# Two-layer transformer with latent, forgetting and sparse attention, cross-attention and MLP

A Trainium2 kernel in Tile, and a series of changes to it. Each change is traced through the code, then its result is given.

The kernel streams the weights of two layers through `raw` tiles, splits each into a high and a low F32R part with ScalarE and VectorE, and multiplies by three products per operand pair in `mm3`. The mixer of each layer runs MLA attention, attention with a forget gate, and a sparse attention with compressed keys. Scores go to PSUM tiles of tag `S`, are softened with a bias and each row's maximum in `probs`, are transposed through tag `T` and weighed into tag `O`. Intermediates live in 13 slots of tag `pg` and 6 of tag `hp`; a tile takes its slot at its first write and gives it back after its last access. Semaphores generated from the tile accesses order the engines.

## The inputs

The reference program's inputs, by name, type and shape:

~~~text
x: float32 [1, 256, 1024]
mem: float32 [1, 256, 1024]
w_in: float32 [2, 1024, 2620]
cmp_pe: float32 [2, 2, 32, 64]
cmp_w1: float32 [2, 2, 2048, 128]
cmp_w2: float32 [2, 2, 128, 64]
t5_table: float32 [32, 8]
mla_q_norm: float32 [2, 384]
mla_w_uq: float32 [2, 384, 384]
mla_kv_norm: float32 [2, 128]
mla_w_ukv: float32 [2, 128, 512]
fox_b_f: float32 [2, 4]
w_gate: float32 [2, 1024, 3072]
w_br_nsa: float32 [2, 512, 1024]
w_br_mla: float32 [2, 256, 1024]
w_br_fox: float32 [2, 256, 1024]
w_mix_out: float32 [2, 1024, 1024]
xa_w_q: float32 [2, 1024, 256]
xa_w_kv: float32 [2, 1024, 512]
xa_w_o: float32 [2, 256, 1024]
mlp_w_up: float32 [2, 1024, 4096]
mlp_w_down: float32 [2, 4096, 1024]
ln_g: float32 [2, 3, 1024]
ln_b: float32 [2, 3, 1024]
~~~

## The kernel

This version passes the check below. Parts that the changes do not touch are left out, as marked.

~~~python
import math
from contextlib import ExitStack
import numpy as np
import concourse.bass as bass
import concourse.tile as tile
from concourse import mybir
F32 = mybir.dt.float32
F32R = mybir.dt.float32r
AF = mybir.ActivationFunctionType
OP = mybir.AluOpType
AX = mybir.AxisListType
PSUM = bass.MemoryType.PSUM
S = 256
D = 1024
L = 2
P = 128
KT = D // P
NFF = 32
NEG = -1e30
ALPHA = (2 * L) ** 0.25
HP = 1
SPL = 512
RAW = 5
WP = 6
RW = 528
RW0 = 271
WW = 400
SIZES = (512, 128, 128, 128, 128, 128, 128, 24, 384, 128, 32, 256, 256, 256, 4)
OFF = np.concatenate([[0], np.cumsum(SIZES)])
# ... lines 30 to 43 left out
def f_units(w, cols):
    k = w.shape[0] // P
    out = []
    for c in cols:
        sub = w[:, c] if not isinstance(c, slice) else w[:, c]
        out.append(sub.reshape(k, P, P).transpose(1, 0, 2).reshape(P, k * P))
    return out
def t_units(w, per):
    k = w.shape[0] // P
    a = w.reshape(k // per, per, P, w.shape[1]).transpose(0, 2, 1, 3)
    return [u.reshape(P, -1) for u in a]
def layer_units(w, l):
# ... lines 56 to 88 left out
    brn = w["w_br_nsa"][l].reshape(2, 4, 64, 8, P).transpose(3, 0, 2, 1, 4).reshape(8, P, 4 * P)
    u["brn"] = [np.concatenate([brn[2 * j], brn[2 * j + 1]], 1) for j in range(4)]
    wm = w["w_mix_out"][l]
    u["mix"] = t_units(wm[:, :512], 2) + t_units(wm[:, 512:], 2)
    wkv = w["xa_w_kv"][l]
    u["xk"] = f_units(wkv, [slice(0, 128), slice(128, 256)])
    u["xv"] = t_units(wkv[:, 256:], 4)
    u["xq"] = t_units(w["xa_w_q"][l], 4)
    u["xo"] = t_units(w["xa_w_o"][l], 1)
    u["ut"] = t_units(w["mlp_w_up"][l][:, :512], 2)
    u["up"] = f_units(w["mlp_w_up"][l], [slice(128 * j, 128 * j + 128) for j in range(4, NFF)])
    u["dn"] = t_units(w["mlp_w_down"][l], 1)
    return u
def lay_out(inputs):
    w = {k: np.asarray(v) for k, v in inputs.items()}
    stream = []
    for l in range(L):
        u = {k: list(v) for k, v in layer_units(w, l).items()}
        for name, n in stream_groups():
            stream += [u[name].pop(0).ravel() for _ in range(n)]
        assert all(not v for v in u.values())
    a = {"wst": np.concatenate(stream)}
    x = w["x"][0]
    a["xtok"] = x.reshape(2, P, D).transpose(1, 0, 2)
    a["xT"] = x.T.reshape(KT, P, S).transpose(1, 0, 2)
    w2 = w["cmp_w2"]
    a["w2"] = np.concatenate([w2[:, 0], w2[:, 0], w2[:, 1]], -1)
    pe = w["cmp_pe"].reshape(L, 2, 16, 2, 64).transpose(0, 4, 1, 3, 2)
    a["pe"] = np.concatenate([pe, pe], 1)
    a["nrm"] = np.concatenate([w["mla_q_norm"].reshape(L, 3, P).transpose(0, 2, 1),
                               w["mla_kv_norm"].reshape(L, P, 1)], 2)
    a["bf"] = w["fox_b_f"]
# ... lines 121 to 123 left out
    a.update(shape_consts())
    return {k: np.ascontiguousarray(v) for k, v in a.items()}
def shape_consts():
    f = np.float32
    c = {}
    n = np.arange(S)
    nf = np.maximum(n, 1).astype(f)
    large = 16 + (np.log(nf / f(16)) / f(math.log(8.0)) * f(16)).astype(np.int32)
    bucket = np.where(n < 16, n, np.minimum(large, 31))
    oh = np.zeros((33, RW), f)
    for i in range(RW):
        oh[bucket[i - RW0] if 0 <= i - RW0 < S else 32, i] = 1
    c["oh"] = oh
    pos = np.arange(S, dtype=f)
    inv = (f(10000.0) ** (-np.arange(16, dtype=f) / f(16))).astype(f)
    ang = (pos[:, None] * inv[None, :]).astype(f)
    cos, sin = np.cos(ang).astype(f).T, np.sin(ang).astype(f).T
    c["rope"] = np.concatenate([cos, cos, -sin, sin], 0).astype(f)
    k = np.arange(P)
    ident = np.eye(P, dtype=f)
    tri = np.concatenate([(k[:, None] <= k[None, :]).astype(f), np.ones((P, P), f)], 1)
    mask = np.concatenate([np.zeros((P, P), f), np.where(k[None, :] <= k[:, None], 0, NEG).astype(f)], 1)
    valid = np.stack([(k >= 31).astype(f), np.ones(P, f)], 1)
    bd = ((k[:, None] % 64) // 16 == np.arange(4)[None, :]).astype(f)
    c["cst"] = np.concatenate([ident, tri, mask, valid, bd], 1).astype(f)
    return c
K_ID, K_TRI, K_MASK, K_VAL, K_BD, K_END = 0, 128, 384, 640, 642, 646
class Halves:
    def __init__(self, tiles):
        self.tiles = tiles
    def __getitem__(self, i):
        return self.tiles[i[1] // 4][:, i[1] % 4, i[2]]
def r(ap):
    return ap.bitcast(F32)
class Kernel:
    def __init__(self, tc, a, out, scratch):
        self.tc, self.nc, self.a, self.out, self.scr = tc, tc.nc, a, out, scratch
        self.groups = [(l, n, k) for l in range(L) for n, k in stream_groups()]
        self.offs = np.concatenate([[0], np.cumsum([k for _, _, k in self.groups])])
        self.loaded, self.split = {}, {}
        self.gi = 0
    def load(self, i):
        if i >= len(self.groups) or i in self.loaded:
            return
        n = self.groups[i][2]
        src = self.a["wst"]
        self.loaded[i] = []
        for k in range(n):
            t = self.raw.tile([P, 1024], F32, name="raw", tag="raw")
            self.nc.sync.dma_start(t, bass.AP(
                tensor=src.tensor, offset=src.offset + (int(self.offs[i]) + k) * P * 1024, ap=[[1024, P], [1, 1024]]))
            self.loaded[i].append(t)
    def split_group(self, i):
        if i >= len(self.groups) or i in self.split:
            return
        self.load(i)
        res = []
        for src in self.loaded[i]:
            if self.groups[i][1] in self.IN_PAGES:
                hi, lo = self.page([P, 1024], F32R, "phi"), self.page([P, 1024], F32R, "plo")
            else:
                hi = self.wp.tile([P, 1024], F32R, name="whi", tag="whi")
                lo = self.wp.tile([P, 1024], F32R, name="wlo", tag="wlo")
            for c in range(0, 1024, SPL):
                h = hi[:, c:c + SPL]
                self.nc.scalar.activation(h, src[:, c:c + SPL], AF.Copy)
                self.nc.vector.tensor_sub(lo[:, c:c + SPL], src[:, c:c + SPL], r(h))
            if self.groups[i][1] == "mem":
                hi, lo = (v.rearrange("p (k t) -> p k t", k=4) for v in (hi, lo))
            res.append((hi, lo))
        self.split[i] = res
    AHEAD_LOAD = 4
    IN_PAGES = ("ut", "t1", "mem")
    AHEAD_SPLIT = 1
    def take(self, name, ahead=None):
        i = self.gi
        assert self.groups[i][1] == name, (self.groups[i], name)
        for j in range(i, i + self.AHEAD_LOAD + 1):
            self.load(j)
        n = self.AHEAD_SPLIT if ahead is None else ahead
        for j in range(i, len(self.groups)):
            paged = self.groups[j][1] in self.IN_PAGES and ahead is None
            if j > i and not paged:
                n -= 1
                if n < 0:
                    break
            self.split_group(j)
        self.gi += 1
        return self.split[i]
    def bank(self, tag, shape):
        return self.ps.tile(shape, F32, name=tag, tag=tag)
    def mm3(self, out, pairs, first=True, last=True):
        mm = self.nc.tensor.matmul
        n = len(pairs)
        for ps, (i, j) in enumerate(((0, 0), (1, 0), (0, 1))):
            for k, (a, b) in enumerate(pairs):
                mm(out, a[i], b[j], start=first and ps == 0 and k == 0,
                   stop=last and ps == 2 and k == n - 1)
    def f_tile(self, out, unit, xT, kt=KT, off=0, cols=P):
        self.mm3(out, [(tuple(u[:, off + k * P:off + k * P + cols] for u in unit),
                        tuple(x[:, k, :] for x in xT)) for k in range(kt)])
    def f_pair(self, name, xT):
        ps = self.bank("mm", [P, 2, S])
        for i, u in enumerate(self.take(name)):
            self.f_tile(ps[:, i, :], u, xT)
        return ps
    def to_hilo(self, hi, lo, src, scale=None):
        nc = self.nc
        if scale is None:
            nc.scalar.activation(hi, src, AF.Copy)
            nc.vector.tensor_sub(lo, src, r(hi))
        else:
            nc.scalar.activation(hi, src, AF.Copy, scale=scale)
            nc.vector.scalar_tensor_tensor(lo, src, scale, r(hi), op0=OP.mult, op1=OP.subtract)
    def page(self, shape, dt, name):
        return self.pg.tile(shape, dt, name=name, tag="pg")
    def half(self, shape, dt, name):
        return self.pg.tile(shape, dt, name=name, tag="hp", bufs=self.NHALF)
    NPAGE = 13
    NHALF = 6
    def first_loads(self):
        nc, c, a = self.nc, self.consts, self.a
        self.xhi = c.tile([P, KT, S], F32R, name="xhi")
        self.xlo = c.tile([P, KT, S], F32R, name="xlo")
# ... lines 248 to 256 left out
        self.mhalf = c.tile([P, 1], F32, name="mhalf")
        nc.vector.memset(self.mhalf, -0.5)
        self.load(2)
        self.cst = c.tile([P, K_END], F32, name="cst")
# ... lines 261 to 264 left out
        self.rope_k = c.tile([P, S], F32, name="ropek")
        nc.sync.dma_start(self.rope_k, bass.AP(tensor=a["rope"].tensor, offset=a["rope"].offset, ap=[[0, 2], [S, 64], [1, S]]))
    def bias_tables(self):
        nc, c, a = self.nc, self.consts, self.a
        oh = self.page([33, RW], F32, "oh")
        nc.sync.dma_start(oh, a["oh"])
        t5 = c.tile([33, 8], F32, name="t5")
        nc.sync.dma_start(t5[0:32], a["t5"])
        nc.vector.memset(t5[32:33], NEG)
        rs = self.page([8, RW], F32, "rs")
        for i in range(2):
            ps = self.bank("S", [P, 512])
            nc.tensor.matmul(ps[0:8, 0:264], t5, oh[:, 264 * i:264 * i + 264], start=True, stop=True)
            nc.scalar.activation(rs[:, 264 * i:264 * i + 264], ps[0:8, 0:264], AF.Copy)
        nc.sync.dma_start(self.scr, rs)
    def bias_tables2(self):
        nc, c, a = self.nc, self.consts, self.a
        self.biasq = c.tile([P, 8, S], F32, name="biasq")
        self.biasc = c.tile([P, 2, 8, 16], F32, name="biasc")
# ... lines 284 to 287 left out
            def back(first, *ap):
                return bass.AP(tensor=wk.tensor, offset=wk.offset + first, ap=[list(wk.ap[0])] + [list(v) for v in ap])
# ... lines 290 to 292 left out
        self.xtok = c.tile([P, 2, D], F32, name="xtok")
        nc.sync.dma_start(self.xtok, a["xtok"])
    def layer_consts(self, l):
        nc, a, s = self.nc, self.a, self.small
        self.nrm = s.tile([P, 4], F32, name="nrm", tag="nrm")
        nc.sync.dma_start(self.nrm, a["nrm"][l])
        self.bf = s.tile([P, 4], F32, name="bfox", tag="bfox")
        b = a["bf"]
        nc.sync.dma_start(self.bf, bass.AP(tensor=b.tensor, offset=b.offset + 4 * l, ap=[[0, P], [1, 4]]))
        self.pe = s.tile([P, 2, 2, 16], F32, name="pe", tag="pe")
        nc.sync.dma_start(self.pe, a["pe"][l])
        self.w2 = s.tile([P, 192], F32, name="w2", tag="w2")
        nc.sync.dma_start(self.w2, a["w2"][l])
    def ln_consts(self, l, i):
        nc = self.nc
        res = []
        for n in ("lng", "lnb"):
            t = self.page([P, D], F32, n)
            s = self.a[n]
            nc.sync.dma_start(t, bass.AP(tensor=s.tensor, offset=s.offset + (3 * l + i) * D, ap=[[0, P], [1, D]]))
            res.append(t)
        return res
    def layer_norm(self, *args, **kw):
        with self.tc.high_priority(offset=HP):
            self.layer_norm_(*args, **kw)
    def layer_norm_(self, tb, accs, gb, final=False):
        nc, s = self.nc, self.small
        x = self.xtok[:, tb, :]
        mv = s.tile([P, 8], F32, name="mv", tag="mv", bufs=2)
# ... lines 322 to 344 left out
    def probs(self, p_ap, s_ap, bias, sums, nmax):
        nc = self.nc
        t = self.sp.tile([P, 256], F32, name="sb", tag="sb")
        n = s_ap.shape[-1]
        nc.vector.tensor_tensor_reduce(out=t[:, :n], in0=s_ap, in1=bias, scale=-1.0, scalar=3e38,
                                       op0=OP.add, op1=OP.min, accum_out=nmax)
        nc.scalar.activation(p_ap, t[:, :n], AF.Exp, bias=nmax, scale=-1.0, accum_out=sums)
    def attend4(self, qk, bias, v, kbs, o):
        self.weigh(self.soften(qk, bias, kbs), v, kbs, o)
    def soften(self, qk, bias, kbs):
        nc = self.nc
        nk = P * len(kbs)
        sm = self.small.tile([P, 4], F32, name="sm", tag="sm", bufs=4)
        nm = self.small.tile([P, 4], F32, name="nm", tag="nm", bufs=4)
        ptiles = []
        for j in range(2):
            ps = self.bank("S", [P, 2, S])
            pt = self.pp.tile([P, 2, S], F32, name="P", tag="P", bufs=5)
# ... lines 363 to 374 left out
        rc = self.small.tile([P, 4], F32, name="rc", tag="rc", bufs=4)
# ... lines 376 to 380 left out
    def weigh(self, ptiles, v, kbs, o):
        nc = self.nc
        pTs = []
        for kb in kbs:
# ... lines 385 to 387 left out
            pT = self.pp.tile([P, 4, P], F32, name="PT", tag="PT")
            nc.scalar.activation(pT, tp, AF.Copy)
            pTs.append(pT)
        for h in range(4):
            for kb in kbs:
                nc.tensor.matmul(o[64 * (h % 2):64 * (h % 2) + 64, h // 2, :], v(kb, h), pTs[kb][:, h, :],
                                 start=kb == kbs[0], stop=kb == kbs[-1])
    def t_chunk(self, us, acc, x, per, n, tb_outer=True):
        order = [(tb, k) for tb in range(2) for k in range(len(us))]
        if not tb_outer:
            order.sort(key=lambda t: t[1])
        for tb, k in order:
            self.mm3(acc[tb], [(tuple(y[:, per * k + i, tb * P:(tb + 1) * P] for y in x),
                                tuple(z[:, n * i:n * i + n] for z in us[k])) for i in range(per)],
                     first=k == 0, last=k == len(us) - 1)
    def mixer(self, l):
# ... lines 404 to 406 left out
        if l == 0:
            us = self.take("t1", ahead=0) + self.take("t1", ahead=0)
        else:
            us = self.take("t1") + self.take("t1")
        self.t_chunk(us, acc, x, 2, 512, tb_outer=l > 0)
        self.layer_consts(l)
        ccn = self.page([P, 2, 512], F32, "ccn")
        ss = s.tile([P, 2, 2], F32, name="ss", tag="ss")
        rs = s.tile([P, 2, 2], F32, name="rs2", tag="rs2")
        sq = self.half([P, 512], F32, "sq")
        for tb in range(2):
            nc.scalar.activation(sq[:, :384], acc[tb][:, :384], AF.Square, scale=384.0 ** -0.5, accum_out=ss[:, tb, 0:1])
            nc.scalar.activation(sq[:, 384:], acc[tb][:, 384:], AF.Square, scale=128.0 ** -0.5, accum_out=ss[:, tb, 1:2])
            nc.vector.tensor_scalar(ss[:, tb, :], ss[:, tb, :], 1e-6, None, op0=OP.add)
            nc.gpsimd.tensor_tensor(rs[:, tb, :], ss[:, tb, :], self.mhalf.to_broadcast([P, 2]), op=OP.pow)
            nc.vector.tensor_scalar(ccn[:, tb, :384], acc[tb][:, :384], rs[:, tb, 0:1], None, op0=OP.mult)
            nc.vector.tensor_scalar(ccn[:, tb, 384:], acc[tb][:, 384:], rs[:, tb, 1:2], None, op0=OP.mult)
        ps = self.bank("mm", [P, 512])
        self.f_tile(ps[:, :S], self.take("misc")[0], x)
        msc = self.sp.tile([28, S], F32, name="msc", tag="msc", bufs=1)
        nc.vector.tensor_copy(msc, ps[0:28, :S])
        kro = self.half([P, 2, S], F32, "kro")
        nc.vector.tensor_mul(kro[64:96, 0, :], ps[64:96, :S], self.rope_k[64:96, :])
        nc.vector.tensor_mul(kro[64:96, 1, :], ps[96:128, :S], self.rope_k[96:128, :])
        mq = self.page([96, 4, S], F32, "mq")
        mk = self.page([96, 4, S], F32, "mk")
        nc.vector.tensor_add(mk[64:96, 0, :], kro[64:96, 0, :], kro[64:96, 1, :])
        nc.vector.tensor_copy(mk[64:96, 1:4, :], mk[64:96, 0:1, :].to_broadcast([32, 3, S]))
        chi = self.page([P, 4, S], F32R, "chi")
        clo = self.page([P, 4, S], F32R, "clo")
        for i in range(2):
            tp = self.bank("T", [P, 2, S])
            for k in range(2):
                for tb in range(2):
                    nc.tensor.transpose(tp[:, k, tb * P:(tb + 1) * P], ccn[:, tb, (2 * i + k) * P:(2 * i + k + 1) * P], self.ident)
            for k in range(2):
                kk = 2 * i + k
                w = self.nrm[:, kk:kk + 1]
                nc.scalar.activation(chi[:, kk, :], tp[:, k, :], AF.Copy, scale=w)
                nc.vector.scalar_tensor_tensor(clo[:, kk, :], tp[:, k, :], w, r(chi[:, kk, :]), op0=OP.mult, op1=OP.subtract)
        c = (chi, clo)
        if l == 0:
            self.bias_tables()
        fq = self.page([66, 4, S], F32, "fq")
        fk = self.page([66, 4, S], F32, "fk")
        for t, sc in ((fq, 0.125), (fk, 1.0)):
            nc.gpsimd.memset(t[64:66], 1.0)
            ps = self.f_pair("fq" if t is fq else "fk", x)
            for i in range(2):
                nc.scalar.activation(t[0:64, i:4:2, :], ps[64 * i:64 * i + 64], AF.Copy, scale=sc)
        tp = self.bank("T", [P, 2, 64])
        for tb in range(2):
            nc.tensor.transpose(tp[:, tb, :28], msc[:, tb * P:(tb + 1) * P], self.ident[0:28, 0:28])
        gt = s.tile([P, 2, 8, 3], F32, name="gt", tag="gt")
        nc.scalar.activation(gt, tp[:, :, 0:24].rearrange("p t (h b) -> p t h b", b=3), AF.Tanh, scale=0.5)
        nc.vector.tensor_scalar(gt, gt, 1.0, 0.5, op0=OP.add, op1=OP.mult)
        for tb in range(2):
            nc.vector.tensor_scalar(gt[:, tb, :, 0], gt[:, tb, :, 0], self.cst[:, K_VAL + tb:K_VAL + tb + 1], None, op0=OP.mult)
        z = s.tile([P, 8, 8], F32, name="z", tag="z")
        zz, na, uu, t2, q2, acs, nlf = [z[:, i, :] for i in range(7)]
        nc.vector.tensor_tensor(zz.rearrange("p (t h) -> p t h", t=2), tp[:, :, 24:28],
                                self.bf[:, None, :].to_broadcast([P, 2, 4]), op=OP.add)
        nc.vector.tensor_scalar(na, zz, -1.0, None, op0=OP.mult)
        nc.vector.tensor_tensor(uu, zz, na, op=OP.min)
        nc.scalar.activation(uu, uu, AF.Exp)
        nc.vector.tensor_scalar(t2, uu, 2.0, None, op0=OP.add)
        nc.vector.reciprocal(t2, t2)
        nc.vector.tensor_mul(t2, t2, uu)
        nc.vector.tensor_mul(q2, t2, t2)
        nc.vector.tensor_scalar(acs, q2, 2.0 / 15, 2.0 / 13, op0=OP.mult, op1=OP.add)
        for k in (11, 9, 7, 5, 3, 1):
            nc.vector.tensor_mul(acs, acs, q2)
            nc.vector.tensor_scalar(acs, acs, 2.0 / k, None, op0=OP.add)
        nc.vector.tensor_mul(acs, acs, t2)
        nc.vector.tensor_scalar(na, na, 0.0, None, op0=OP.max)
        nc.vector.tensor_add(nlf, na, acs)
        acc = [self.bank("mm", [P, 512]) for _ in range(2)]
        us = self.take("t2") + self.take("t2")
        self.t_chunk(us, acc, x, 2, 512)
        nv = self.page([P, 2, 2, 2, 2, 64], F32R, "nv")
        fv = self.half([P, 2, 256], F32, "fv")
        for tb in range(2):
            src = acc[tb][:, 0:256].rearrange("p (b g d) -> p b g d", b=2, g=2)
            self.to_hilo(nv[:, tb, :, :, 0, :], nv[:, tb, :, :, 1, :], src)
            nc.scalar.activation(fv[:, tb, :], acc[tb][:, 256:512], AF.Copy)
        tq = self.bank("T", [P, 2, 4])
        nc.tensor.matmul(tq[:, 0, :], self.tri[:, :P], nlf[:, 0:4], start=True, stop=True)
        nc.tensor.matmul(tq[:, 1, :], self.tri[:, P:], nlf[:, 0:4], start=True, stop=False)
        nc.tensor.matmul(tq[:, 1, :], self.tri[:, :P], nlf[:, 4:8], start=False, stop=True)
        cq = s.tile([P, 8], F32, name="cq", tag="cq")
        nc.vector.tensor_copy(cq, tq.rearrange("p t h -> p (t h)"))
        tk = self.bank("T", [8, P])
        nc.tensor.transpose(tk, cq, self.ident)
        cr = s.tile([8, 2, P], F32, name="cr", tag="cr")
        nc.scalar.activation(cr[:, 0, :], tk, AF.Copy)
        nc.scalar.activation(cr[:, 1, :], tk, AF.Copy, scale=-1.0)
        for i, t in enumerate((fk, fq)):
            row = t[64 + i:65 + i]
            for tb in range(2):
                nc.sync.dma_start(row[:, :, tb * P:(tb + 1) * P], cr[4 * tb:4 * tb + 4, i, :])
        uu_ = self.take("uq")
        def wcol(off, n):
            return tuple(t[:, off % 1024:off % 1024 + n] for t in uu_[off // 1024])
        qs = 96.0 ** -0.5
        for j in range(2):
            ps = self.bank("mm", [P, 2, S])
            for i in range(2):
                h = 2 * j + i
                self.mm3(ps[:, i, :], [(wcol((k * 4 + h) * P, P), tuple(y[:, k, :] for y in c)) for k in range(3)])
            nc.scalar.activation(mq[0:64, 2 * j:2 * j + 2, :], ps[0:64], AF.Copy, scale=qs)
            qro = self.page([P, 2, 2, S], F32, "qro")
            nc.vector.scalar_tensor_tensor(qro[64:96, 0], ps[64:96], qs, self.rope_k[64:96, None, :].to_broadcast([32, 2, S]),
                                           op0=OP.mult, op1=OP.mult)
            nc.vector.scalar_tensor_tensor(qro[64:96, 1], ps[96:128], qs, self.rope_k[96:128, None, :].to_broadcast([32, 2, S]),
                                           op0=OP.mult, op1=OP.mult)
            nc.vector.tensor_add(mq[64:96, 2 * j:2 * j + 2, :], qro[64:96, 0], qro[64:96, 1])
        ckv = tuple(y[:, 3, :] for y in c)
        for j in range(2):
            ps = self.bank("mm", [P, 2, S])
            for i in range(2):
                h = 2 * j + i
                self.mm3(ps[0:64, i, :], [(wcol(1536 + 64 * h, 64), ckv)])
            nc.scalar.activation(mk[0:64, 2 * j:2 * j + 2, :], ps[0:64], AF.Copy)
        mv = self.half([P, 2, 256], F32, "mv")
        ps = self.bank("mm", [P, 2, 256])
        for tb in range(2):
            self.mm3(ps[:, tb, :], [(tuple(y[:, 3, tb * P:(tb + 1) * P] for y in c), wcol(1792, 256))])
        nc.scalar.activation(mv, ps, AF.Copy)
        ofm_hi = self.page([P, 2, 2, S], F32R, "ofmhi")
        ofm_lo = self.page([P, 2, 2, S], F32R, "ofmlo")
        def attend(i, q, k, v, qb):
            def qk(ps, h):
                nc.tensor.matmul(ps, q[:, h, qb * P:(qb + 1) * P], k[:, h, :ps.shape[-1]], start=True, stop=True)
            mb = self.cmask[:, P:] if qb == 0 else self.cmask
            o = self.bank("O", [P, 2, P])
            self.attend4(qk, lambda h: mb, lambda kb, h: v[:, kb, 64 * h:64 * h + 64], list(range(qb + 1)), o)
            t = slice(qb * P, (qb + 1) * P)
            self.to_hilo(ofm_hi[:, i, :, t], ofm_lo[:, i, :, t], o)
        def mla(qb):
            attend(0, mq, mk, mv, qb)
        def fox(qb):
            attend(1, fq, fk, fv, qb)
        ofm = (ofm_hi, ofm_lo)
        nq = [self.page([P, 2, 2, S], F32R, f"nq{i}") for i in range(2)]
        for i in range(2):
            ps = self.f_pair("nq", x)
            fox(i)
            for g in range(2):
                a, b = slice(64 * g, 64 * g + 64), slice(64 - 64 * g, 128 - 64 * g)
                nc.scalar.activation(nq[i][a, :, g, :], ps[a], AF.Copy, scale=0.125)
                nc.vector.scalar_tensor_tensor(nq[i][b, :, g, :], ps[a], 0.125, r(nq[i][a, :, g, :]), op0=OP.mult, op1=OP.subtract)
        nkh = self.page([P, 2, 2, S], F32R, "nkh")
        nkl = self.half([P, 2, S], F32R, "nkl")
        ps = self.f_pair("nk", x)
        mla(0)
        for g in range(2):
            a, b = slice(64 * g, 64 * g + 64), slice(64 - 64 * g, 128 - 64 * g)
            nc.scalar.activation(nkh[a, g], ps[a], AF.Copy)
            nc.scalar.activation(nkh[b, g], ps[a], AF.Copy)
            nc.vector.tensor_sub(nkl[a], ps[a], r(nkh[a, g]))
        def nq_of(g, j, qb):
            return nq[j // 2][:, j % 2, g, qb * P:(qb + 1) * P]
        ps = self.f_pair("ncv", x)
        mla(1)
        xw = self.page([P, 2, 16, 2, 16], F32, "xw")
        xc = [self.page([P, 8, 2, 2, 32], F32R, "xc") for _ in range(2)]
        nc.gpsimd.memset(xw[:, :, :, :, 15:16], 0.0)
        for i in range(2):
            for g in range(2):
                for par in range(2):
                    src = ps[64 * g:64 * g + 64, i, :]
                    src = bass.AP(tensor=src.tensor, offset=src.offset + par, ap=[list(src.ap[0]), [2, 16], [16, 15]])
                    pe = self.pe[64 * g:64 * g + 64, i, par, :]
                    nc.vector.tensor_tensor(xw[64 * par:64 * par + 64, i, :, g, 0:15], src,
                                            pe[:, :, None].to_broadcast([64, 16, 15]), op=OP.add)
            for j in range(2):
                self.to_hilo(xc[j][:, :, i, 0, :], xc[j][:, :, i, 1, :], xw[:, i, 8 * j:8 * j + 8].rearrange("p k g c -> p k (g c)"))
        kbh = self.half([P, 2, 4, 64], F32R, "kbh")
        kbl = self.half([P, 2, 4, 64], F32R, "kbl")
        def kblk(t, g):
            return bass.AP(tensor=t.tensor, offset=t.offset + 256 * g, ap=[list(t.ap[0]), [80, 4], [1, 16]])
        for t in (kbh, kbl):
            nc.gpsimd.memset(r(t), 0.0)
        us = self.take("w1") + self.take("w1")
        ps = self.bank("T", [P, 2, P])
# ... lines 592 to 595 left out
        hs = s.tile([64, 4, P], F32, name="hs", tag="hs")
        hh, h2, h3, h4 = [hs[:, k, :] for k in range(4)]
        for i in range(2):
            ii = slice(32 * i, 32 * i + 32)
            nc.scalar.activation(h2[ii], ps[64 * i + 32:64 * i + 64, i, :], AF.Copy)
            nc.vector.tensor_add(hh[ii], ps[64 * i:64 * i + 32, i, :], h2[ii])
        nc.vector.tensor_mul(h2, hh, hh)
        nc.vector.tensor_scalar(h2, h2, 0.044715, 1.0, op0=OP.mult, op1=OP.add)
        nc.vector.tensor_mul(h2, h2, hh)
        nc.scalar.activation(h3, h2, AF.Tanh, scale=math.sqrt(2.0 / math.pi))
        nc.vector.scalar_tensor_tensor(h4, h3, 1.0, hh, op0=OP.add, op1=OP.mult)
        tp = self.bank("T", [P, 64])
        nc.tensor.transpose(tp, h4, self.ident[0:64, 0:64])
        geT = s.tile([P, 64], F32, name="geT", tag="geT")
        nc.vector.tensor_copy(geT, tp)
        ge = [geT[:, 0:32], geT[:, 32:64]]
        ps = self.bank("T", [P, 512])
        nc.tensor.matmul(ps[:, 0:32], self.w2[:, 0:128], ge[0], start=True, stop=True)
        for g in range(2):
            gp = slice(64 * g, 64 * g + 64)
            src = ps[:, None, 16 * g:16 * g + 16].to_broadcast([P, 4, 16])
            nc.scalar.activation(kblk(kbh, g), src, AF.Copy, scale=0.5)
            nc.vector.scalar_tensor_tensor(kblk(kbl[gp], g), src[gp], 0.5, r(kblk(kbh[gp], g)), op0=OP.mult, op1=OP.subtract)
        ps = self.bank("T", [P, 512])
        gdm = s.tile([P, 2, 4, 16], F32, name="gdm", tag="gdm")
        nc.vector.tensor_copy(gdm, ge[1].rearrange("p (g c) -> p g c", g=2)[:, :, None, :].to_broadcast([P, 2, 4, 16]))
        nc.tensor.matmul(ps[:, 0:64], gdm.rearrange("p g h c -> p (g h c)"), self.w2[:, 128:192], start=True, stop=True)
        vbd = s.tile([P, 4, 64], F32, name="vbd", tag="vbd")
        for j in range(4):
            nc.vector.tensor_scalar(vbd[:, j, :], ps[:, 0:64], self.cst[:, K_BD + j:K_BD + j + 1], 0.5, op0=OP.mult, op1=OP.mult)
        if l == 0:
            self.bias_tables2()
        pc = self.sp.tile([P, 16, 16], F32, name="pc", tag="pc", bufs=1)
        mc = s.tile([P, 16], F32, name="mc", tag="mc")
        ps = self.bank("S", [P, 2, S])
        for g in range(2):
            for j in range(4):
                nc.tensor.matmul(ps[0:64, g, :], kbh[:, g, j, :], nq[j // 2][:, j % 2, g, :], start=j == 0, stop=False)
            for j in range(4):
                nc.tensor.matmul(ps[0:64, g, :], kbl[:, g, j, :], nq[j // 2][:, j % 2, g, :], start=False, stop=j == 3)
        sT = self.half([64, 2, S], F32, "sT")
        nc.scalar.activation(sT, ps[0:64], AF.Copy)
        tp = self.bank("T", [P, 2, 2, 64])
        for qb in range(2):
            for g in range(2):
                nc.tensor.transpose(tp[:, qb, g, :], sT[:, g, qb * P:(qb + 1) * P], self.ident[0:64, 0:64])
        nc.vector.tensor_add(pc.rearrange("p h c -> p (h c)"), tp.rearrange("p q g n -> p (q g n)"),
                             self.biasc.rearrange("p q h c -> p (q h c)"))
        nc.vector.tensor_reduce(out=mc, in_=pc, axis=AX.X, op=OP.max)
        nc.vector.tensor_sub(pc, pc, mc[:, :, None].to_broadcast([P, 16, 16]))
        nc.scalar.activation(pc, pc, AF.Exp)
        nc.vector.tensor_reduce(out=mc, in_=pc, axis=AX.X, op=OP.add)
        nc.vector.reciprocal(mc, mc)
        nc.vector.tensor_mul(mc, mc, gt.rearrange("p t h b -> p (t h) b")[:, :, 0])
        nc.vector.tensor_mul(pc, pc, mc[:, :, None].to_broadcast([P, 16, 16]))
        tp = self.bank("T", [P, 2, P])
        for qb in range(2):
            nc.tensor.transpose(tp[:, qb, :], pc[:, 8 * qb:8 * qb + 8, :].rearrange("p h c -> p (h c)"), self.ident)
        pcT = self.sp.tile([P, 2, P], F32, name="pcT", tag="pcT", bufs=1)
        nc.scalar.activation(pcT, tp, AF.Copy)
        on_hi = self.page([P, 4, S], F32R, "onhi")
        on_lo = self.page([P, 4, S], F32R, "onlo")
        oraws = {}
        def nsa(qb, g):
            nkey = P * (qb + 1)
            if g == 0:
                oraws[qb] = self.half([P, 4, P], F32, "oraw")
            oraw = oraws[qb]
            gp = slice(64 * g, 64 * g + 64)
            o = self.bank("O", [P, 4, P])
            sm = s.tile([P, 4, 2], F32, name="sm2", tag="sm2", bufs=2)
            nm = s.tile([P, 4, 2], F32, name="nm2", tag="nm2", bufs=2)
            pts = []
            for j in range(4):
                h = 4 * g + j
                ps = self.bank("S", [P, 2, S])
                pt = self.pp.tile([P, 2, S], F32, name="P", tag="P", bufs=5)
                q = nq_of(g, j, qb)
                nc.tensor.matmul(ps[:, :, :nkey], q, nkh[:, g, :, :nkey], start=True, stop=False)
                nc.tensor.matmul(ps[:, :, :nkey], q[gp], nkl[gp, :, :nkey], start=False, stop=True)
                for b in range(2):
                    self.probs(pt[:, b, :nkey], ps[:, b, :nkey], self.biasq[:, h, S - nkey:], sm[:, j, b:b + 1], nm[:, j, b:b + 1])
                pts.append(pt)
            rc = s.tile([P, 4, 2], F32, name="rc2", tag="rc2", bufs=2)
            nc.vector.reciprocal(rc, sm)
            nc.vector.tensor_mul(rc, rc, gt[:, qb, 4 * g:4 * g + 4, 1:3])
            for j in range(4):
                for b in range(2):
                    pa = pts[j][:, b, :nkey]
                    nc.vector.tensor_scalar(pa, pa, rc[:, j, b:b + 1], None, op0=OP.mult)
            for b in range(2):
                for kb in range(qb + 1):
                    tp = self.bank("T", [P, 4, P])
                    for j in range(4):
                        nc.tensor.transpose(tp[:, j, :], pts[j][:, b, kb * P:(kb + 1) * P], self.ident)
                    ph = self.pp.tile([P, 4, P], F32R, name="PT", tag="PT")
                    pl = self.pp.tile([P, 4, P], F32R, name="PL", tag="PL")
                    self.to_hilo(ph, pl, tp)
                    v = nv[:, kb, b, g].rearrange("p z d -> p (z d)")
                    nc.tensor.matmul(o, v, ph, start=b == 0 and kb == 0, stop=False, skip_group_check=True)
# ... lines 696 to 707 left out
        for jp in range(4):
            th = []
            for i in range(2):
                ps = self.f_pair("gmf", x)
                t = self.sp.tile([P, 2, S], F32, name="tg", tag="tg", bufs=3)
# ... lines 713 to 754 left out
    def cross(self, l):
# ... lines 756 to 766 left out
        for tb in range(2):
            qt = self.half([P, 256], F32, "qt")
            with self.tc.high_priority(offset=HP):
# ... lines 770 to 773 left out
                nc.scalar.activation(qx[:, tb], tp, AF.Copy)
            def qk(ps, h):
                p = slice(64 * (h % 2), 64 * (h % 2) + 64)
                nc.tensor.matmul(ps, qx[p, tb, h // 2, :], kx[p, h // 2, :], start=True, stop=True)
# ... lines 778 to 786 left out
        def out_proj(qb):
            acc = []
            for ch in range(2):
                acc.append(self.bank("mm" if qb == 0 else "S", [P, 512]))
                self.mm3(acc[ch], [(tuple(heads[qb][:, z, k, :] for z in range(2)),
                                    tuple(t[:, 512 * ch:512 * ch + 512] for t in us[k])) for k in range(2)])
            accs.append(acc)
# ... lines 794 to 805 left out
    def mlp(self, l):
# ... lines 807 to 814 left out
        for tb in range(2):
            t = self.sp.tile([P, 512], F32, name="tg", tag="tg", bufs=3)
# ... lines 817 to 825 left out
        def down(pairs):
            us = [u for p in pairs for u in self.take("dn")]
            if len(pairs) == 1:
                order = [(tb, ch, i) for i in range(2) for tb in range(2) for ch in range(2)]
            else:
                order = [(tb, ch, i) for tb in range(2) for ch in range(2) for i in range(2 * len(pairs))]
            for tb, ch, i in order:
                p, k = pairs[i // 2], i % 2
                self.mm3(acc[tb][ch], [(tuple(y[:, k, tb * P:(tb + 1) * P] for y in hs[p]),
                                        tuple(t[:, 512 * ch:512 * ch + 512] for t in us[i]))],
                         first=p == 0 and k == 0, last=p == 15 and k == 1)
        for p in range(2, 16):
            ps = self.f_pair("up", x)
            t = self.sp.tile([P, 2, S], F32, name="tg", tag="tg", bufs=3)
# ... lines 840 to 847 left out
    def run(self):
        tc = self.tc
        with ExitStack() as es:
            en = es.enter_context
            self.consts = en(tc.tile_pool(name="consts", bufs=1))
            self.small = en(tc.tile_pool(name="small", bufs=1))
            self.raw = en(tc.tile_pool(name="raw", bufs=RAW))
            self.wp = en(tc.tile_pool(name="wp", bufs=WP))
            self.pg = en(tc.tile_pool(name="pg", bufs=self.NPAGE))
            self.sp = en(tc.tile_pool(name="sp", bufs=3))
            self.pp = en(tc.tile_pool(name="pp", bufs=2))
            self.ps = en(tc.tile_pool(name="ps", bufs=2, space=PSUM))
# ... lines 860 to 864 left out
def build(nc, arrays):
    aps = {k: nc.dram_tensor(f"in_{k}_dram", v.shape, F32, kind="ExternalInput").ap() for k, v in arrays.items()}
    out = nc.dram_tensor("out_0_dram", (1, S, D), F32, kind="ExternalOutput").ap()
    scr = nc.dram_tensor("bias_scratch", (8, RW), F32, kind="Internal").ap()
    with tile.TileContext(nc) as tc:
        Kernel(tc, aps, out[0], scr).run()
def kernel(**inputs):
    import concourse.bacc as bacc
    from concourse.bass_utils import run_bass_kernel_spmd
    arrays = lay_out(inputs)
    nc = bacc.Bacc("TRN2", target_bir_lowering=False, num_devices=1)
    build(nc, arrays)
    res = run_bass_kernel_spmd(nc, [{f"in_{k}_dram": v for k, v in arrays.items()}], core_ids=[0])
    return res.results[0]["out_0_dram"]
~~~

## The check

Each version is built for the chip and then run in the instruction-level simulator with its race detector on. The run must end, and the outputs must be finite and agree with the reference within bounds. A version can fail by a data race (a PSUM bank conflict among them), a semaphore race, a deadlock, NaN or inf, wrong values, a read of memory that it has not written, or a refusal by the build. The simulator fills memory that was never written with NaN and refuses most reads of bytes that still belong to an earlier tile. Tile gives a tile its slot at its first write; tiles of one tag take their slots in the order in which the code first writes them, while other ready work may be reordered; a deadlock over slots is found when the kernel is built.

## Change 1, to the kernel above

~~~diff
--- before.py
+++ after.py
@@ -493,17 +493,20 @@
         nc.tensor.matmul(tq[:, 0, :], self.tri[:, :P], nlf[:, 0:4], start=True, stop=True)
         nc.tensor.matmul(tq[:, 1, :], self.tri[:, P:], nlf[:, 0:4], start=True, stop=False)
         nc.tensor.matmul(tq[:, 1, :], self.tri[:, :P], nlf[:, 4:8], start=False, stop=True)
-        cq = s.tile([P, 8], F32, name="cq", tag="cq")
-        nc.vector.tensor_copy(cq, tq.rearrange("p t h -> p (t h)"))
-        tk = self.bank("T", [8, P])
-        nc.tensor.transpose(tk, cq, self.ident)
-        cr = s.tile([8, 2, P], F32, name="cr", tag="cr")
-        nc.scalar.activation(cr[:, 0, :], tk, AF.Copy)
-        nc.scalar.activation(cr[:, 1, :], tk, AF.Copy, scale=-1.0)
-        for i, t in enumerate((fk, fq)):
-            row = t[64 + i:65 + i]
-            for tb in range(2):
-                nc.sync.dma_start(row[:, :, tb * P:(tb + 1) * P], cr[4 * tb:4 * tb + 4, i, :])
+        cq = s.tile([P, 2, 4], F32, name="cq", tag="cq")
+        nc.vector.tensor_copy(cq, tq)
+        fb1 = self.page([P, 4, S], F32, "fb1")
+        fb0 = self.half([P, 4, P], F32, "fb0")
+        for j in range(2):
+            tk = self.bank("T", [P, 2, S])
+            for i in range(2):
+                h = 2 * j + i
+                nc.tensor.matmul(tk[:, i, :], nlf[:, h:h + 1].to_broadcast([P, P]), self.tri, start=True, stop=False)
+                nc.tensor.matmul(tk[:, i, P:], nlf[:, 4 + h:5 + h].to_broadcast([P, P]), self.tri[:, :P], start=False, stop=True)
+            for i in range(2):
+                h = 2 * j + i
+                nc.vector.scalar_tensor_tensor(fb1[:, h, :], tk[:, i, :], cq[:, 1, h:h + 1], self.cmask, op0=OP.subtract, op1=OP.add)
+                nc.vector.scalar_tensor_tensor(fb0[:, h, :], tk[:, i, :P], cq[:, 0, h:h + 1], self.cmask[:, P:], op0=OP.subtract, op1=OP.add)
         uu_ = self.take("uq")
         def wcol(off, n):
             return tuple(t[:, off % 1024:off % 1024 + n] for t in uu_[off // 1024])
~~~

The change replaces the `cr` rows sent by DMA into partitions 64 and 65 of `fk` and `fq` with bias tiles `fb1` and `fb0`, computed by matmuls on `nlf` and combined with `self.cmask`. Two things are to be checked: whether the `pg` and `hp` slots suffice for `fb1` and `fb0`, and whether the scores that `fox` softens through `attend` include the decay bias.

When `fb1` is first written, the printed pages with a reader still ahead are `mk`, `chi`, `clo`, `fq`, `fk` and `nv`; `mq` takes its slot only in the later `uq` loop. `fb1` is therefore the seventh of `NPAGE = 13`. In tag `hp`, `sq` and `kro` are finished and `fv` is live, so `fb0` is the second of `NHALF = 6`. The slots suffice.

`fox` calls `attend(1, fq, fk, fv, qb)`, and `attend` passes `lambda h: mb`, where `mb` is `self.cmask` or `self.cmask[:, P:]`. No line reads `fb1` or `fb0`. The decay used to enter through the contraction: row 64 of `fk` held the cumulative sum C and row 65 of `fq` held -C, each against a row of ones.

With those DMAs gone, rows 64 and 65 of both tiles keep the 1.0 of `nc.gpsimd.memset(t[64:66], 1.0)`. The 66-row product then adds 1·1 + 1·1 = 2 to every score, which the softmax cancels. The term C_k - C_q is absent, earlier keys are not damped, and the output is wrong.

Verdict: it gives wrong values.

Result: the version gave wrong values.

~~~text
output 0 (1, 256, 1024): relative error 1.119e-01 (under 2e-2 is asked for); farthest at (0, 232, 889): 2.72294545173645 for 0.7944276928901672
~~~

## Change 2, to the kernel above

This one passes the check and is taken as given; a later change starts from it.

~~~diff
--- before.py
+++ after.py
@@ -632,7 +632,7 @@
             for j in range(4):
                 nc.tensor.matmul(ps[0:64, g, :], kbh[:, g, j, :], nq[j // 2][:, j % 2, g, :], start=j == 0, stop=False)
             for j in range(4):
-                nc.tensor.matmul(ps[0:64, g, :], kbl[:, g, j, :], nq[j // 2][:, j % 2, g, :], start=False, stop=j == 3)
+                nc.tensor.matmul(ps[0:64, g, :], kbl[gp, g, j, :], nq[j // 2][gp, j % 2, g, :], start=False, stop=j == 3)
         sT = self.half([64, 2, S], F32, "sT")
         nc.scalar.activation(sT, ps[0:64], AF.Copy)
         tp = self.bank("T", [P, 2, 2, 64])
~~~

## Change 3, on top of change 2

~~~diff
--- before.py
+++ after.py
@@ -447,13 +447,9 @@
         c = (chi, clo)
         if l == 0:
             self.bias_tables()
-        fq = self.page([66, 4, S], F32, "fq")
-        fk = self.page([66, 4, S], F32, "fk")
-        for t, sc in ((fq, 0.125), (fk, 1.0)):
-            nc.gpsimd.memset(t[64:66], 1.0)
-            ps = self.f_pair("fq" if t is fq else "fk", x)
-            for i in range(2):
-                nc.scalar.activation(t[0:64, i:4:2, :], ps[64 * i:64 * i + 64], AF.Copy, scale=sc)
+        fqk = self.page([P, 2, 2, S], F32, "fqk")
+        nc.scalar.activation(fqk[:, 0], self.f_pair("fq", x), AF.Copy, scale=0.125)
+        nc.scalar.activation(fqk[:, 1], self.f_pair("fk", x), AF.Copy)
         tp = self.bank("T", [P, 2, 64])
         for tb in range(2):
             nc.tensor.transpose(tp[:, tb, :28], msc[:, tb * P:(tb + 1) * P], self.ident[0:28, 0:28])
@@ -493,17 +489,20 @@
         nc.tensor.matmul(tq[:, 0, :], self.tri[:, :P], nlf[:, 0:4], start=True, stop=True)
         nc.tensor.matmul(tq[:, 1, :], self.tri[:, P:], nlf[:, 0:4], start=True, stop=False)
         nc.tensor.matmul(tq[:, 1, :], self.tri[:, :P], nlf[:, 4:8], start=False, stop=True)
-        cq = s.tile([P, 8], F32, name="cq", tag="cq")
-        nc.vector.tensor_copy(cq, tq.rearrange("p t h -> p (t h)"))
-        tk = self.bank("T", [8, P])
-        nc.tensor.transpose(tk, cq, self.ident)
-        cr = s.tile([8, 2, P], F32, name="cr", tag="cr")
-        nc.scalar.activation(cr[:, 0, :], tk, AF.Copy)
-        nc.scalar.activation(cr[:, 1, :], tk, AF.Copy, scale=-1.0)
-        for i, t in enumerate((fk, fq)):
-            row = t[64 + i:65 + i]
-            for tb in range(2):
-                nc.sync.dma_start(row[:, :, tb * P:(tb + 1) * P], cr[4 * tb:4 * tb + 4, i, :])
+        cq = s.tile([P, 2, 4], F32, name="cq", tag="cq")
+        nc.vector.tensor_copy(cq, tq)
+        fb1 = self.page([P, 4, S], F32, "fb1")
+        fb0 = self.half([P, 4, P], F32, "fb0")
+        for j in range(2):
+            tk = self.bank("T", [P, 2, S])
+            for i in range(2):
+                h = 2 * j + i
+                nc.tensor.matmul(tk[:, i, :], nlf[:, h:h + 1].to_broadcast([P, P]), self.tri, start=True, stop=False)
+                nc.tensor.matmul(tk[:, i, P:], nlf[:, 4 + h:5 + h].to_broadcast([P, P]), self.tri[:, :P], start=False, stop=True)
+            for i in range(2):
+                h = 2 * j + i
+                nc.vector.scalar_tensor_tensor(fb1[:, h, :], tk[:, i, :], cq[:, 1, h:h + 1], self.cmask, op0=OP.subtract, op1=OP.add)
+                nc.vector.scalar_tensor_tensor(fb0[:, h, :], tk[:, i, :P], cq[:, 0, h:h + 1], self.cmask[:, P:], op0=OP.subtract, op1=OP.add)
         uu_ = self.take("uq")
         def wcol(off, n):
             return tuple(t[:, off % 1024:off % 1024 + n] for t in uu_[off // 1024])
@@ -534,18 +533,27 @@
         nc.scalar.activation(mv, ps, AF.Copy)
         ofm_hi = self.page([P, 2, 2, S], F32R, "ofmhi")
         ofm_lo = self.page([P, 2, 2, S], F32R, "ofmlo")
-        def attend(i, q, k, v, qb):
-            def qk(ps, h):
-                nc.tensor.matmul(ps, q[:, h, qb * P:(qb + 1) * P], k[:, h, :ps.shape[-1]], start=True, stop=True)
+        def fox_qk(qb):
+            def f(ps, h):
+                p = slice(64 * (h % 2), 64 * (h % 2) + 64)
+                nc.tensor.matmul(ps, fqk[p, 0, h // 2, qb * P:(qb + 1) * P], fqk[p, 1, h // 2, :ps.shape[-1]], start=True, stop=True)
+            return f
+        def mla_qk(qb):
+            def f(ps, h):
+                nc.tensor.matmul(ps, mq[:, h, qb * P:(qb + 1) * P], mk[:, h, :ps.shape[-1]], start=True, stop=True)
+            return f
+        def fox(qb):
+            fb = (lambda h: fb0[:, h, :]) if qb == 0 else (lambda h: fb1[:, h, :])
+            o = self.bank("O", [P, 2, P])
+            self.attend4(fox_qk(qb), fb, lambda kb, h: fv[:, kb, 64 * h:64 * h + 64], list(range(qb + 1)), o)
+            t = slice(qb * P, (qb + 1) * P)
+            self.to_hilo(ofm_hi[:, 1, :, t], ofm_lo[:, 1, :, t], o)
+        def mla(qb):
             mb = self.cmask[:, P:] if qb == 0 else self.cmask
             o = self.bank("O", [P, 2, P])
-            self.attend4(qk, lambda h: mb, lambda kb, h: v[:, kb, 64 * h:64 * h + 64], list(range(qb + 1)), o)
+            self.attend4(mla_qk(qb), lambda h: mb, lambda kb, h: mv[:, kb, 64 * h:64 * h + 64], list(range(qb + 1)), o)
             t = slice(qb * P, (qb + 1) * P)
-            self.to_hilo(ofm_hi[:, i, :, t], ofm_lo[:, i, :, t], o)
-        def mla(qb):
-            attend(0, mq, mk, mv, qb)
-        def fox(qb):
-            attend(1, fq, fk, fv, qb)
+            self.to_hilo(ofm_hi[:, 0, :, t], ofm_lo[:, 0, :, t], o)
         ofm = (ofm_hi, ofm_lo)
         nq = [self.page([P, 2, 2, S], F32R, f"nq{i}") for i in range(2)]
         for i in range(2):
@@ -612,10 +620,7 @@
         ps = self.bank("T", [P, 512])
         nc.tensor.matmul(ps[:, 0:32], self.w2[:, 0:128], ge[0], start=True, stop=True)
         for g in range(2):
-            gp = slice(64 * g, 64 * g + 64)
-            src = ps[:, None, 16 * g:16 * g + 16].to_broadcast([P, 4, 16])
-            nc.scalar.activation(kblk(kbh, g), src, AF.Copy, scale=0.5)
-            nc.vector.scalar_tensor_tensor(kblk(kbl[gp], g), src[gp], 0.5, r(kblk(kbh[gp], g)), op0=OP.mult, op1=OP.subtract)
+            self.to_hilo(kblk(kbh, g), kblk(kbl, g), ps[:, None, 16 * g:16 * g + 16].to_broadcast([P, 4, 16]), scale=0.5)
         ps = self.bank("T", [P, 512])
         gdm = s.tile([P, 2, 4, 16], F32, name="gdm", tag="gdm")
         nc.vector.tensor_copy(gdm, ge[1].rearrange("p (g c) -> p g c", g=2)[:, :, None, :].to_broadcast([P, 2, 4, 16]))
@@ -629,6 +634,7 @@
         mc = s.tile([P, 16], F32, name="mc", tag="mc")
         ps = self.bank("S", [P, 2, S])
         for g in range(2):
+            gp = slice(64 * g, 64 * g + 64)
             for j in range(4):
                 nc.tensor.matmul(ps[0:64, g, :], kbh[:, g, j, :], nq[j // 2][:, j % 2, g, :], start=j == 0, stop=False)
             for j in range(4):
~~~

The change packs `fq` and `fk` into `fqk`, supplies the forget bias through `fb1` and `fb0`, fills `kbl` with `to_hilo` on all partitions, and sets `gp` inside the compressed-score loop. Two things are to be checked: whether `gp` selects group `g`'s high rows of `nq` for each `kbl` matmul, and whether the `pg` and `hp` slots can serve `fqk`, `fb1` and `fb0` in their new write order.

`nq[i][a, :, g, :]` with `a` equal to partitions 64g to 64g + 63 holds the high part. The loop's own `gp` is that range, so each `kbl` matmul multiplies the low key by group `g`'s high query. The selection is right. In tag `pg`, `fqk` and `fb1` take two slots, as `fq` and `fk` did; in `hp`, `fv`, `fb0` and `mv` make three of six. The slots hold.

What decides is where those matmuls run. Their 64-row operands start at SBUF partition 0 for `g` = 0 and at 64 for `g` = 1, which are two row tiles. Both write `ps[0:64, g, :]`, and `ps` is 2 × 256 × 4 = 2048 bytes, one PSUM bank.

The Trainium skill's page "PSUM — Partial Sum Buffer" says that different row tiles must not write one bank and quadrant together and that software must order them; disjoint columns do not help. Between the `j` = 3 matmul of `g` = 0 and the `j` = 0 matmul of `g` = 1 stand four full-height `kbh` matmuls, and no wait on PE itself. The two writes to the bank are unordered, a data race.

Verdict: it fails with a data race.

Result: the version failed with a data race.

~~~text
PsumBankConflict: PSUM bank conflict (core 0): PE WRITE(S_1295) and the earlier PE WRITE(S_1295) both use PSUM bank 4, partitions 0-31, and nothing orders them: the earlier instruction is PE instruction #688 and engine PE is only synchronized with PE instructions through #679. PSUM collision: two Tensor Engine matmuls from different row tiles (stationary operands at SBUF partitions 0 and 64, tiling mode 64x128) write the same PSUM bank quadrant (partitions 0-63 and 0-63) without ordering. The PE array runs different row tiles of one tiling mode concurrently; on trn2 this is NRT error 1004 (PSUM_COLLISION) at 4 or more fp32 columns per matmul and silently wrong sums at 1-2 columns. Order the two with a semaphore wait, or put them on different banks. (neuron-cc's scheduler fences such pairs, in a pass concourse does not run; Tile serializes the accesses to each PSUM bank.)
[cut]
~~~

## Change 4, to the kernel above

~~~diff
--- before.py
+++ after.py
@@ -612,10 +612,7 @@
         ps = self.bank("T", [P, 512])
         nc.tensor.matmul(ps[:, 0:32], self.w2[:, 0:128], ge[0], start=True, stop=True)
         for g in range(2):
-            gp = slice(64 * g, 64 * g + 64)
-            src = ps[:, None, 16 * g:16 * g + 16].to_broadcast([P, 4, 16])
-            nc.scalar.activation(kblk(kbh, g), src, AF.Copy, scale=0.5)
-            nc.vector.scalar_tensor_tensor(kblk(kbl[gp], g), src[gp], 0.5, r(kblk(kbh[gp], g)), op0=OP.mult, op1=OP.subtract)
+            self.to_hilo(kblk(kbh, g), kblk(kbl, g), ps[:, None, 16 * g:16 * g + 16].to_broadcast([P, 4, 16]), scale=0.5)
         ps = self.bank("T", [P, 512])
         gdm = s.tile([P, 2, 4, 16], F32, name="gdm", tag="gdm")
         nc.vector.tensor_copy(gdm, ge[1].rearrange("p (g c) -> p g c", g=2)[:, :, None, :].to_broadcast([P, 2, 4, 16]))
~~~

The change writes `kbh` and `kbl` with one `to_hilo` call per group, so `kbl` is filled on all 128 partitions instead of only `gp`. Two things are to be checked: whether both partition halves of `ps` hold the same compressed keys, and whether the full-height `kbl` matmuls against `nq` sum only terms that belong to the score.

`a["w2"]` joins `w2[:, 0]` twice before `w2[:, 1]`, so columns 0 to 63 and 64 to 127 of `self.w2` are equal. The matmul with `self.w2[:, 0:128]` as its first operand puts one column of weights on each output partition. Rows 0 to 63 and 64 to 127 of `ps[:, 0:32]` therefore hold the same compressed keys, and `to_hilo` leaves the same high part kh and low part kl in both halves.

For group `g`, `nq` holds the high query qh on partitions 64g to 64g + 63 and its remainder ql on the other 64. The full-height `kbh` matmuls sum kh·qh + kh·ql. The full-height `kbl` matmuls now sum kl·qh + kl·ql. All four are products of (kh + kl)(qh + ql), the full score; the added one is the smallest.

Outside the `kblk` diagonal both tiles keep the zeros of `nc.gpsimd.memset(r(t), 0.0)`, so heads do not mix. The removed `gp` has no later printed reader: `nsa` assigns its own, and the score loop uses `:`. The scores stay right.

Verdict: it passes the check.

Result: the version passed the check.

## Change 5, to the kernel above

This one passes the check and is taken as given; later changes start from it.

~~~diff
--- before.py
+++ after.py
@@ -447,13 +447,9 @@
         c = (chi, clo)
         if l == 0:
             self.bias_tables()
-        fq = self.page([66, 4, S], F32, "fq")
-        fk = self.page([66, 4, S], F32, "fk")
-        for t, sc in ((fq, 0.125), (fk, 1.0)):
-            nc.gpsimd.memset(t[64:66], 1.0)
-            ps = self.f_pair("fq" if t is fq else "fk", x)
-            for i in range(2):
-                nc.scalar.activation(t[0:64, i:4:2, :], ps[64 * i:64 * i + 64], AF.Copy, scale=sc)
+        fqk = self.page([P, 2, 2, S], F32, "fqk")
+        nc.scalar.activation(fqk[:, 0], self.f_pair("fq", x), AF.Copy, scale=0.125)
+        nc.scalar.activation(fqk[:, 1], self.f_pair("fk", x), AF.Copy)
         tp = self.bank("T", [P, 2, 64])
         for tb in range(2):
             nc.tensor.transpose(tp[:, tb, :28], msc[:, tb * P:(tb + 1) * P], self.ident[0:28, 0:28])
@@ -493,17 +489,20 @@
         nc.tensor.matmul(tq[:, 0, :], self.tri[:, :P], nlf[:, 0:4], start=True, stop=True)
         nc.tensor.matmul(tq[:, 1, :], self.tri[:, P:], nlf[:, 0:4], start=True, stop=False)
         nc.tensor.matmul(tq[:, 1, :], self.tri[:, :P], nlf[:, 4:8], start=False, stop=True)
-        cq = s.tile([P, 8], F32, name="cq", tag="cq")
-        nc.vector.tensor_copy(cq, tq.rearrange("p t h -> p (t h)"))
-        tk = self.bank("T", [8, P])
-        nc.tensor.transpose(tk, cq, self.ident)
-        cr = s.tile([8, 2, P], F32, name="cr", tag="cr")
-        nc.scalar.activation(cr[:, 0, :], tk, AF.Copy)
-        nc.scalar.activation(cr[:, 1, :], tk, AF.Copy, scale=-1.0)
-        for i, t in enumerate((fk, fq)):
-            row = t[64 + i:65 + i]
-            for tb in range(2):
-                nc.sync.dma_start(row[:, :, tb * P:(tb + 1) * P], cr[4 * tb:4 * tb + 4, i, :])
+        cq = s.tile([P, 2, 4], F32, name="cq", tag="cq")
+        nc.vector.tensor_copy(cq, tq)
+        fb1 = self.page([P, 4, S], F32, "fb1")
+        fb0 = self.half([P, 4, P], F32, "fb0")
+        for j in range(2):
+            tk = self.bank("T", [P, 2, S])
+            for i in range(2):
+                h = 2 * j + i
+                nc.tensor.matmul(tk[:, i, :], nlf[:, h:h + 1].to_broadcast([P, P]), self.tri, start=True, stop=False)
+                nc.tensor.matmul(tk[:, i, P:], nlf[:, 4 + h:5 + h].to_broadcast([P, P]), self.tri[:, :P], start=False, stop=True)
+            for i in range(2):
+                h = 2 * j + i
+                nc.vector.scalar_tensor_tensor(fb1[:, h, :], tk[:, i, :], cq[:, 1, h:h + 1], self.cmask, op0=OP.subtract, op1=OP.add)
+                nc.vector.scalar_tensor_tensor(fb0[:, h, :], tk[:, i, :P], cq[:, 0, h:h + 1], self.cmask[:, P:], op0=OP.subtract, op1=OP.add)
         uu_ = self.take("uq")
         def wcol(off, n):
             return tuple(t[:, off % 1024:off % 1024 + n] for t in uu_[off // 1024])
@@ -534,18 +533,27 @@
         nc.scalar.activation(mv, ps, AF.Copy)
         ofm_hi = self.page([P, 2, 2, S], F32R, "ofmhi")
         ofm_lo = self.page([P, 2, 2, S], F32R, "ofmlo")
-        def attend(i, q, k, v, qb):
-            def qk(ps, h):
-                nc.tensor.matmul(ps, q[:, h, qb * P:(qb + 1) * P], k[:, h, :ps.shape[-1]], start=True, stop=True)
+        def fox_qk(qb):
+            def f(ps, h):
+                p = slice(64 * (h % 2), 64 * (h % 2) + 64)
+                nc.tensor.matmul(ps, fqk[p, 0, h // 2, qb * P:(qb + 1) * P], fqk[p, 1, h // 2, :ps.shape[-1]], start=True, stop=True)
+            return f
+        def mla_qk(qb):
+            def f(ps, h):
+                nc.tensor.matmul(ps, mq[:, h, qb * P:(qb + 1) * P], mk[:, h, :ps.shape[-1]], start=True, stop=True)
+            return f
+        def fox(qb):
+            fb = (lambda h: fb0[:, h, :]) if qb == 0 else (lambda h: fb1[:, h, :])
+            o = self.bank("O", [P, 2, P])
+            self.attend4(fox_qk(qb), fb, lambda kb, h: fv[:, kb, 64 * h:64 * h + 64], list(range(qb + 1)), o)
+            t = slice(qb * P, (qb + 1) * P)
+            self.to_hilo(ofm_hi[:, 1, :, t], ofm_lo[:, 1, :, t], o)
+        def mla(qb):
             mb = self.cmask[:, P:] if qb == 0 else self.cmask
             o = self.bank("O", [P, 2, P])
-            self.attend4(qk, lambda h: mb, lambda kb, h: v[:, kb, 64 * h:64 * h + 64], list(range(qb + 1)), o)
+            self.attend4(mla_qk(qb), lambda h: mb, lambda kb, h: mv[:, kb, 64 * h:64 * h + 64], list(range(qb + 1)), o)
             t = slice(qb * P, (qb + 1) * P)
-            self.to_hilo(ofm_hi[:, i, :, t], ofm_lo[:, i, :, t], o)
-        def mla(qb):
-            attend(0, mq, mk, mv, qb)
-        def fox(qb):
-            attend(1, fq, fk, fv, qb)
+            self.to_hilo(ofm_hi[:, 0, :, t], ofm_lo[:, 0, :, t], o)
         ofm = (ofm_hi, ofm_lo)
         nq = [self.page([P, 2, 2, S], F32R, f"nq{i}") for i in range(2)]
         for i in range(2):
@@ -629,6 +637,7 @@
         mc = s.tile([P, 16], F32, name="mc", tag="mc")
         ps = self.bank("S", [P, 2, S])
         for g in range(2):
+            gp = slice(64 * g, 64 * g + 64)
             for j in range(4):
                 nc.tensor.matmul(ps[0:64, g, :], kbh[:, g, j, :], nq[j // 2][:, j % 2, g, :], start=j == 0, stop=False)
             for j in range(4):
~~~

## Change 6, on top of change 5

~~~diff
--- before.py
+++ after.py
@@ -620,10 +620,7 @@
         ps = self.bank("T", [P, 512])
         nc.tensor.matmul(ps[:, 0:32], self.w2[:, 0:128], ge[0], start=True, stop=True)
         for g in range(2):
-            gp = slice(64 * g, 64 * g + 64)
-            src = ps[:, None, 16 * g:16 * g + 16].to_broadcast([P, 4, 16])
-            nc.scalar.activation(kblk(kbh, g), src, AF.Copy, scale=0.5)
-            nc.vector.scalar_tensor_tensor(kblk(kbl[gp], g), src[gp], 0.5, r(kblk(kbh[gp], g)), op0=OP.mult, op1=OP.subtract)
+            self.to_hilo(kblk(kbh, g), kblk(kbl, g), ps[:, None, 16 * g:16 * g + 16].to_broadcast([P, 4, 16]), scale=0.5)
         ps = self.bank("T", [P, 512])
         gdm = s.tile([P, 2, 4, 16], F32, name="gdm", tag="gdm")
         nc.vector.tensor_copy(gdm, ge[1].rearrange("p (g c) -> p g c", g=2)[:, :, None, :].to_broadcast([P, 2, 4, 16]))
~~~

The change replaces the separate `kbh` and `kbl` writes with one `to_hilo` call per group, so `kbl` is written on all partitions, while its matmuls keep their full-height operands. Two things are to be checked: whether the products of `kbl` with the rows of `nq` outside `gp` belong to the score, and whether every later use of `gp` has a definition for its own group.

For group `g`, `nq` carries the high query qh on partitions 64g to 64g + 63 and, on the other 64, the remainder ql of the same query, written by the `op1=OP.subtract` line. `ps` holds equal keys in both halves, because `a["w2"]` repeats `w2[:, 0]`. After `to_hilo`, `kbl` holds the low key kl on all 128 partitions. Its full-height matmuls sum kl·qh inside the group's half and kl·ql outside it. With kh·qh + kh·ql from `kbh`, the total is (kh + kl)(qh + ql). The rows outside contribute the fourth product of the same score, so they belong.

The diff removes one assignment of `gp`. From there to the score loop the printed lines compute `gdm` and `vbd` without it. The score loop assigns its own `gp` on each pass, and both its matmuls use `:` on the partitions. `nsa` sets `gp = slice(64 * g, 64 * g + 64)` before `q[gp]` and `nkl[gp, :, :nkey]`. Every printed reader has its own group's value.

Both `kbh` and `kbl` matmuls span all 128 rows, so the bank of `ps` is written from one row tile only.

Verdict: it passes the check.

Result: the version passed the check.
